# A change to a kernel

A Trainium2 kernel in Tile for eight cores. Each change is traced through the code before it is run; then its result is given, and at the end why.

## The inputs

From the reference program:

~~~python
D_MODEL = 1024
BATCH = 1
SEQ = 1024
DEPTH = 1
CHUNK = 64
HEAD_DIM = 64
A_Q_HEADS = 8
A_KV_HEADS = 2
A_GROUP = A_Q_HEADS // A_KV_HEADS
A_WINDOW = 128
A_BAND = A_WINDOW // CHUNK
B_HEADS = 8
B_LEFT_CHUNKS = 8
B_BAND = B_LEFT_CHUNKS + 1
B_REL_CLIP = 256
T5_BUCKETS = 32
T5_MAX_DIST = 128
D_FF = 4 * D_MODEL
EPS = 1e-6
SCALE = HEAD_DIM ** -0.5
NEG = -1e30
A_Q_W = A_Q_HEADS * HEAD_DIM
A_KV_W = A_KV_HEADS * HEAD_DIM
B_W = B_HEADS * HEAD_DIM
MIX_W = A_Q_W + B_W
IN_W = A_Q_W + 2 * A_KV_W + 3 * B_W
kernel_name = "hybrid_swa_sink_chunked_relbias_block"
_drawn_inputs = setup_float32
def setup_float32(seed: int = 0) -> dict:
    key = jax.random.key(0)
    ks = jax.random.split(key, 14)
    f32 = jnp.float32
    nrm = lambda k, shp, sc: jax.random.normal(k, shp, f32) * sc
    return {
        "x": nrm(ks[0], (BATCH, SEQ, D_MODEL), 1.0),
        "w_in": nrm(ks[1], (DEPTH, D_MODEL, IN_W), D_MODEL ** -0.5),
        "b_in": nrm(ks[2], (DEPTH, IN_W), 0.02),
        "w_out": nrm(ks[3], (DEPTH, MIX_W, D_MODEL), MIX_W ** -0.5),
        "sinks": nrm(ks[4], (DEPTH, A_Q_HEADS), 0.5),
        "t5_bias": nrm(ks[5], (T5_BUCKETS, A_Q_HEADS), 0.2),
        "rel_table": nrm(ks[6], (DEPTH, 2 * B_REL_CLIP + 1, B_HEADS), 0.2),
        "g_pre_mix": 1.0 + nrm(ks[7], (DEPTH, D_MODEL), 0.05),
        "g_post_mix": 1.0 + nrm(ks[8], (DEPTH, D_MODEL), 0.05),
        "g_pre_mlp": 1.0 + nrm(ks[9], (DEPTH, D_MODEL), 0.05),
        "g_post_mlp": 1.0 + nrm(ks[10], (DEPTH, D_MODEL), 0.05),
        "w_up": nrm(ks[11], (DEPTH, D_MODEL, D_FF), D_MODEL ** -0.5),
        "w_down": nrm(ks[12], (DEPTH, D_FF, D_MODEL), D_FF ** -0.5),
    }
def setup_float32(seed=0):
    import zlib
    import numpy as np
    out = dict(_drawn_inputs(seed))
    spreads = {}
    factors = {'sinks': 8.0}
    for name, (base, spread) in spreads.items():
        noise = np.random.default_rng([zlib.crc32(name.encode()), seed]).standard_normal(out[name].shape)
        drawn = base * np.exp(spread * noise) if base else spread * noise
        out[name] = __import__('jax').numpy.asarray(drawn.astype(out[name].dtype))
    for name, factor in factors.items():
        out[name] = (out[name] * factor).astype(out[name].dtype)
    return out
def setup_inputs():
    return {k: jnp.asarray(v).astype(jnp.bfloat16) for k, v in setup_float32(0).items()}
~~~

## The kernel

This version passes the check below.

~~~python
from contextlib import ExitStack
import numpy as np
import ml_dtypes
import concourse.bass as bass
from concourse import mybir
from concourse.libnrt import PhysicalAddress, get_fabric
F32 = mybir.dt.float32
BF = mybir.dt.bfloat16
ACT = mybir.ActivationFunctionType
ALU = mybir.AluOpType
AX = ("core_a", "core_b", "hbm")
P = 128
NT = 8
EPS = 1e-6
NEG = -1e30
SEQ = """
dm0:b0 dm1:b1 dm16:b2 dm12:b3 dm14:b0 sq0 dm25:b1 dm15:b2 dm23:b3 sq1 rs0 pw0 dm21:b0 dm22:b1
xs0:xs0 sq2 dm8:b2 rs1 pw1 nT0:b3 gT:b0 mem sq3 emm:b1 ev0 dm17:b2 dm10:b2 gcp xs1:xs1 dm18:b3
dm6:b0 ecp bvm:b2 bT:b3 nT1:b0 rs3 wq4 wq6 dm7:b1 wq0 extA wq7 dm11:b1 wq3 bvc pw3 dm20:b1 wq2
dm4:b2 wq1 rs2 dm3:b1 wq5 pw2 xs3:xs0 dm2:b2 tbm:b1 ev1 nT3:b2 xs2:xs1 Qm0:b0 tbc wk7 wk5 wk2 wk6
dm19:b1 wk1 wk4 sq4 nT2:b1 wk0 wk3 bcp ev3 Vm0:b3 Qe0 rs4 ev2 pw4 sq6 Km0:b2 Ve0 xs4:xs0 sq7 rs6
tam:b0 nT4:b1 pw6 tac Qm1:b3 Ke0 xs6:xs1 sq5 rs7 ev4 pw7 S0:S0 nT6:b0 M0:sc0 Qe1 Vm1:b2 rs5 ev6 pw5
E0:pp0 xs7:xs0 S1:S1 xs5:xs1 Km1:b1 Ve1 M1:sc1 PT0:b3 Ke1 nT5:b0 PE0:pT0 E1:pp1 S3:S0 ev5 PV0:b2
nT7:b1 M3:sc0 OA0:ob0 Km2:b3 OB0 ev7 E3:pp0 PT1:b0 OT0 S2:S1 PE1:pT1 g2T:b1 MX0 PV1:b0 Ke2 M2:sc1
PT3:b2 OA1:ob1 Qm2:b3 OB1 PE3:pT0 E2:pp1 g2c OT1 PV3:b2 MX1 Vm3:b1 OA3:ob0 Qe2 OB3 PT2:b0 Ve3 OT3
S5:S0 PE2:pT1 S4:S1 M5:sc0 PV2:b3 Qm3:b1 OA2:ob1 OB2 MX3 E5:pp0 M4:sc1 OT2 xoT:b0 Vm2:b2 MX2 xoc
E4:pp1 sendA xg PT5:b3 Km3:b0 Qe3 Ve2 PE5:pT0 PT4:b1 Ke3 dm9:b2 PE4:pT1 PV5:b3 S7:S0 OA5:ob0 OB5
so1A:b0 M7:sc0 S6:S1 qa1A OT5 E7:pp0 so0A:b2 M6:sc1 PV4:b1 gg1A qa0A MX5 E6:pp1 yg1A PT7:b3 gg0A
ss1A:b0 yg0A ts1A PE7:pT0 dm5:b2 OA4:ob1 pw1_A PT6:b0 OB4 dg1A OT4 PV7:b2 PE6:pT1 rb1A:b3 OA7:ob0
OB7 MX4 PV6:b0 rh1A OT7 dm24:b1 OA6:ob1 OB6 MX7 dm13:b1 rh2A OT6 MX6 upA0:u0 re1A sendB re2A sq2A
upA2:u1 rlA0 usA0 so1B:b2 rlA2 usA2 so0B:b1 qa1B gg1B yg1B ss2A:b0 qa0B xtA:b3 ts2A gg0B ss1B:b2 xeA
ev2A upA3:u0 yg0B ts1B pw1_B dg1B rb1B:b0 rlA3 upA1:u1 rh1B usA3 rh2B re1B upB3:u0 rlA1 re2B usA1
sq2B upB0:u1 rlB3 usB3 upB1:u0 rlB0 usB0 dnA0 rlB1 usB1 upB2:u1 dnA1 rlB2 usB2 dnA3 dnA4 dnA2
dnB0:b3:b1 dnA5 dnB3 dnB5 dnA6 dnB4 dnA7 dnB2 fq1A fq0A fe1A fe0A fsA:b2 ft1A:b0 fmA dnB1 f21A fpA
fo1A ft0A:b2 dnB6 f20A fo0A fzA xtB:b0 fq0B dnB7 xeB fe0B ft0B:b2 fq1B ss2B:b0 f20B fe1B fsB:b2 ts2B
ev2B ft1B:b0 fmB fpB f21B fo1B fo0B fz1B fz0B
""".split()
def input_shard_spec():
    return {
        "sinks": (None, AX),
        "t5_bias": (None, AX),
        "rel_table": (None, None, AX),
    }
def _t5_onehot():
    starts = [0, 1, 2, 3, 4, 5, 6, 7, 8, 12, 16, 23, 32, 46, 64, 91]
    m = np.zeros((32, 448), np.float32)
    for i in range(319):
        rel = i - 191
        n = abs(rel)
        b = max(j for j in range(16) if starts[j] <= n)
        m[b + (16 if rel > 0 else 0), i] = 1.0
    m[2, 320:448] = 1.0
    return m.astype(ml_dtypes.bfloat16)
def _dst(arm, rank):
    base = arm.logical - arm.logical % 8
    n0 = arm.pa.phys - arm.pa.phys % 8
    for k in range(n0, n0 + 8):
        pa = PhysicalAddress.from_phys(k, node_id=arm.pa.node_id)
        if pa.to_logical() == base + rank:
            mask = get_fabric().get_dma_mask(arm.pa.rid, int(arm.pa.se_id), pa.rid, int(pa.se_id))
            return dict(pid=pa.pnc, routing_id=pa.rid, dma_engine_mask=mask)
    raise AssertionError
def _fused(arm, sem, pairs):
    far_mask, far, near = 0, [], []
    for rank, src, dst in pairs:
        d = _dst(arm, rank)
        end = bass.Dst(dst, rid=d["routing_id"], pnc=d["pid"], write_sem=sem.sem)
        if d["dma_engine_mask"] == 0xFFFF:
            near.append(([src], [end]))
        else:
            far_mask = d["dma_engine_mask"]
            far.append(([src], [end]))
    return [bass.RemoteDMATransfer(dma_engine_mask=far_mask, pieces=far),
            bass.RemoteDMATransfer(dma_engine_mask=0xFFFF ^ far_mask, pieces=near)]
def kernel(tc, ins, outs):
    nc = tc.nc
    x, w_in, b_in, w_out = ins["x"], ins["w_in"], ins["b_in"], ins["w_out"]
    w_up, w_down = ins["w_up"], ins["w_down"]
    out = outs[0]
    PSUM = bass.MemoryType.PSUM
    with tc.manual_schedule(), ExitStack() as es:
        cst = es.enter_context(tc.tile_pool(name="cst", bufs=1))
        wts = es.enter_context(tc.tile_pool(name="wts", bufs=1))
        dram = es.enter_context(tc.tile_pool(name="dram", bufs=1, space=bass.MemoryType.DRAM))
        mix_recv = [cst.tile([P, 8, 64], BF, name=f"mix_recv{s}") for s in range(2)]
        c1 = ExitStack()
        cc = c1.enter_context(tc.collective(
            replica_groups=[list(range(8))], shared_outs=[m[:] for m in mix_recv], sems=2))
        x_sb = wts.tile([P, NT, 1024], BF, name="x_sb")
        w_out_sb = wts.tile([P, 8, 1024], BF, name="w_out_sb")
        w_up_sb = wts.tile([P, 8, 4096], BF, name="w_up_sb")
        w_dn_a = wts.tile([P, 16, 1024], BF, name="w_dn_a")
        st = es.enter_context(tc.tile_pool(name="st", bufs=1))
        ea = ExitStack()
        att = ea.enter_context(tc.tile_pool(name="att", bufs=1))
        wk = ea.enter_context(tc.tile_pool(name="wk", bufs=2))
        chain = []
        SYNC = mybir.DependencyInfo(mybir.DependencyClass.Sync, mybir.DependencyReason.DATA)
        def load(dst, src, window=4):
            d = nc.sync.dma_start(out=dst, in_=src)
            if len(chain) >= window:
                tc.add_manual_dep(d.ins, chain[-window].ins.name, SYNC, reason="load window")
            chain.append(d)
        t5c = cst.tile([32, 1], BF, name="t5c")
        oneh = cst.tile([32, 448], BF, name="oneh")
        idf_d = nc.inline_tensor(np.concatenate(
            [np.eye(P, dtype=np.float32), np.eye(P, dtype=np.float32)[::-1]], 1).astype(ml_dtypes.bfloat16), name="idf_c")
        oneh_d = nc.inline_tensor(_t5_onehot(), name="oneh_c")
        idf = cst.tile([P, 2 * P], BF, name="idf")
        ident, flip = idf[:, 0:P], idf[:, P:2 * P]
        xr = x[0, :, :].rearrange("(t p) d -> p t d", p=P)
        grow = cst.tile([8, P], BF, name="grow")
        grow2 = cst.tile([16, P], BF, name="grow2")
        rel = ins["rel_table"]
        padB = dram.tile([1, 512], BF, name="padB")
        r0 = rel[0, 0:1, :]
        TR = cst.tile([P, 576], BF, name="TR")
        mhalf = cst.tile([P, 2], F32, name="mhalf")
        nc.vector.memset(mhalf[:], -0.5)
        warm = cst.tile([P, 1], F32, name="warm")
        w_sb = att.tile([P, 8, 384], BF, name="w_sb")
        wir = w_in[0, :, :].rearrange("(k p) c -> p k c", p=P)
        wdst = w_sb[:, :, 128:384].rearrange("p k (a c) -> p k a c", a=2)
        bi = b_in[0, :]
        gb3 = cst.tile([3, P + 1], BF, name="gb3")
        nc.vector.memset(gb3[:], 0.0)
        x1T = [cst.tile([P, 4, 2, 64], BF, name=f"x1T{s}") for s in range(2)]
        zed = x1T[0][:].rearrange("p j h q -> p (j h q)")
        nc.vector.memset(zed, 0.0)
        load(x_sb[:, 0, :], xr[:, 0, :], 7)
        nc.scalar.dma_start(out=x_sb[:, 1, :], in_=xr[:, 1, :])
        load(idf[:], idf_d[:, :], 7)
        load(x_sb[:, 2, :], xr[:, 2, :], 7)
        nc.gpsimd.dma_start(out=x_sb[:, 3, :], in_=xr[:, 3, :])
        nc.gpsimd.dma_start(out=padB[:, 128:512], in_=rel[0, 0:384, :].rearrange("a b -> b a"))
        nc.gpsimd.dma_start(out=padB[0, 0:128].unsqueeze(1), in_=bass.AP(r0.tensor, r0.offset, [[0, 128], [1, 1]]))
        nc.gpsimd.dma_start(out=gb3[2:3, P:P + 1], in_=ins["sinks"][:, :])
        nc.scalar.activation(warm[:], mhalf[:, 0:1], ACT.Exp)
        nc.scalar.dma_start(out=t5c[:], in_=ins["t5_bias"][:, :])
        nc.scalar.dma_start(out=oneh[:], in_=oneh_d[:, :])
        nc.scalar.dma_start(out=grow[:], in_=ins["g_pre_mix"][0, :].rearrange("(k p) -> k p", p=P))
        pid = nc.sync.partition_id()
        c_q, c_k = pid * 64, (pid // 4) * 64
        for a in range(2):
            load(w_sb[:, :, a * 64:(a + 1) * 64], wir[:, :, bass.ds(c_q + a * 768, 64)], 7)
        load(gb3[0:1, 0:P].rearrange("o (a c) -> o a c", a=2),
             bi[0:1536].rearrange("(o a c) -> o a c", o=1, a=2)[:, :, bass.ds(c_q, 64)], 7)
        load(gb3[1:3, 0:64], bi[512:768].rearrange("(a c) -> a c", a=2)[:, bass.ds(c_k, 64)], 7)
        load(gb3[1:3, 64:128], bi[1280:2304].rearrange("(a c) -> a c", a=2)[:, bass.ds(c_q, 64)], 7)
        for a in range(2):
            load(wdst[:, :, a, 0:64], wir[:, :, bass.ds(c_k + 512 + a * 128, 64)], 7)
        pa_ = padB[:, :]
        load(TR[:, 0:384], bass.AP(pa_.tensor, pa_.offset + 1, [[1, P], [1, 384]]), 7)
        for a in range(2):
            load(wdst[:, :, a, 64:128], wir[:, :, bass.ds(c_q + 1280 + a * 512, 64)], 7)
        onesb = cst.tile([P, 1], BF, name="onesb")
        nc.vector.memset(onesb[:], 1.0)
        onesf = cst.tile([64, P], F32, name="onesf")
        nc.vector.memset(onesf[:], 1.0)
        xoT = cst.tile([P, 8, P], BF, name="xoT")
        hT = [cst.tile([P, 8, 64], BF, name=f"hT{s}") for s in range(2)]
        ps = es.enter_context(tc.tile_pool(name="ps", bufs=1, space=PSUM))
        esS = ExitStack()
        B = [ps.tile([P, 512], F32, name=f"B{i}") for i in range(4)]
        psS = esS.enter_context(tc.tile_pool(name="psS", bufs=1, space=PSUM))
        SB = [psS.tile([P, 1024], F32, name=f"SB{i}") for i in range(2)]
        xT = att.tile([P, 8, 1024], BF, name="xT")
        QA = att.tile([P, 1024], BF, name="QA")
        QB = att.tile([P, 1024], BF, name="QB")
        KT = att.tile([P, 1024], BF, name="KT")
        V = att.tile([P, NT, P], BF, name="V")
        mixT = [att.tile([P, 4 * P], BF, name=f"mixT{s}") for s in range(2)]
        scs = [att.tile([P, 897], F32, name=f"sc{i}") for i in range(2)]
        pps = [att.tile([P, 897], BF, name=f"pp{i}") for i in range(2)]
        xss = [att.tile([P, 1024], BF, name=f"xs{i}") for i in range(2)]
        pTs = [att.tile([P, 7, P], BF, name=f"pT{i}") for i in range(2)]
        obs = [att.tile([P, P], BF, name=f"ob{i}") for i in range(2)]
        e_sb = mixT[1][0:1, 0:320]
        x_own = x_sb[:, 0, :]
        ss = cst.tile([P, NT], F32, name="ss")
        rs0 = cst.tile([P, NT], F32, name="rs0")
        gv = cst.tile([P, 16], F32, name="gv")
        gv2 = cst.tile([P, 16], F32, name="gv2")
        g12 = cst.tile([P, 8], F32, name="g12")
        bq8 = cst.tile([P, 1], F32, name="bq8")
        bvb = cst.tile([P, P], BF, name="bvb")
        nsnk = cst.tile([P, 1], F32, name="nsnk")
        TB = cst.tile([P, 640], BF, name="TB")
        TA = cst.tile([P, 192], BF, name="TA")
        extA = dram.tile([1, 320], BF, name="extA")
        slot = {}
        def bank():
            return B[slot["b"][0]]
        def bank16():
            return bank()[:].bitcast(BF)
        def emm():
            keep["e"] = bank()
            nc.tensor.matmul(keep["e"][0:1, 0:320], t5c[:, :], oneh[:, 0:320], start=True, stop=True)
        def ecp():
            nc.vector.tensor_copy(e_sb, keep["e"][0:1, 0:320])
        def ext():
            nc.gpsimd.dma_start(out=extA[:, :], in_=e_sb)
            ea_ = extA[:, :]
            for t in range(4, NT):
                load(x_sb[:, t, :], xr[:, t, :], 6)
                if t == 5:
                    load(TR[:, 384:576], bass.AP(ea_.tensor, ea_.offset, [[1, P], [1, 192]]), 6)
            wo = w_out[0, :, :].rearrange("(b r p) d -> b p r d", b=2, p=64)
            wu = w_up[0, :, :].rearrange("(k p) f -> p k f", p=P)
            for b in range(2):
                for r in range(0, 8, 2):
                    load(w_out_sb[b * 64:(b + 1) * 64, r:r + 2, :], wo[b][:, r:r + 2, :])
            for i, g in enumerate(("g_post_mix", "g_pre_mlp")):
                load(grow2[i * 8:(i + 1) * 8, :], ins[g][0, :].rearrange("(k p) -> k p", p=P), 6)
            for a in range(2):
                load(x_own[a * 64:(a + 1) * 64, :], x[0, bass.ds(pid * 64 + a * 512, 64), :], 6)
            for g in range(4):
                for k in range(8):
                    load(w_up_sb[:, k, g * 1024:(g + 1) * 1024], wu[:, k, g * 1024:(g + 1) * 1024], 5)
            for k in range(16):
                load(w_dn_a[:, k, :], wd[:, k, :])
        wd = w_down[0, :, :].rearrange("(k p) d -> p k d", p=P)
        keep = {}
        def gT():
            keep["g"] = bank()[:, 0:4].bitcast(BF)
            nc.tensor.transpose(keep["g"], grow[:], idf[0:8, 0:8])
        def gcp():
            nc.vector.tensor_copy(gv[:, 0:8], keep["g"])
        def bT():
            keep["b3"] = bank()[:, 0:2].bitcast(BF)[:, 0:3]
            nc.tensor.transpose(keep["b3"], gb3[:, 0:P], idf[0:3, 0:3])
        def bcp():
            nc.vector.tensor_copy(gv[:, 8:11], keep["b3"])
            nc.vector.tensor_scalar(bq8[:], gv[:, 8:9], 0.125, None, ALU.mult)
        def g2T():
            keep["g2"] = bank()[:, 0:8].bitcast(BF)
            nc.tensor.transpose(keep["g2"], grow2[:], idf[0:16, 0:16])
        def g2c():
            nc.vector.tensor_copy(gv2[:], keep["g2"])
            nc.vector.tensor_tensor(g12[:], gv2[:, 0:8], gv2[:, 8:16], ALU.mult)
        def bvm():
            keep["bv"] = bank()
            nc.tensor.matmul(keep["bv"][:, 0:P + 1], oneh[0:3, 320:448], gb3[:], start=True, stop=True)
        def bvc():
            nc.vector.tensor_copy(bvb[:], keep["bv"][:, 0:P])
            nc.vector.tensor_scalar(nsnk[:], keep["bv"][:, P:P + 1], -1.0, None, ALU.mult)
        def tbm():
            keep["tb"] = bank()
            nc.tensor.matmul(keep["tb"][:, 0:384], flip, TR[:, 0:384], start=True, stop=True)
        def tbc():
            nc.vector.tensor_copy(TB[:, 256:640], keep["tb"][:, 0:384])
            nc.vector.tensor_copy(TB[:, 0:256], TB[:, 256:257].broadcast_to([P, 256]))
            nc.vector.memset(TB[0:64, 576:640], NEG)
            nc.vector.memset(TB[64:128, 0:64], NEG)
        def tam():
            keep["ta"] = bank()
            nc.tensor.matmul(keep["ta"][:, 0:192], flip, TR[:, 384:576], start=True, stop=True)
        def tac():
            nc.vector.tensor_copy(TA[:], keep["ta"][:, 0:192])
            nc.vector.memset(TA[0:64, 128:192], NEG)
            nc.vector.memset(TA[64:128, 0:64], NEG)
            for i in range(2):
                nc.vector.tensor_copy(scs[i][:, 896:897], nsnk[:])
        def mem():
            nc.gpsimd.memset(QA[64:128, :], 0.0)
            nc.gpsimd.memset(QB[0:64, :], 0.0)
            for i in range(2):
                nc.gpsimd.memset(pps[i][:, 640:704], 0.0)
        def wq(k):
            nc.vector.tensor_scalar(w_sb[:, k, 0:128], w_sb[:, k, 0:128], gv[:, k:k + 1], None, ALU.mult)
        def wk_(k):
            if k < 5:
                nc.vector.tensor_scalar(w_sb[:, k, 128:384], w_sb[:, k, 128:384], gv[:, k:k + 1], None, ALU.mult)
            else:
                nc.scalar.activation(w_sb[:, k, 128:384], w_sb[:, k, 128:384], ACT.Copy, scale=gv[:, k:k + 1])
        def sq(t):
            junk = wk.tile([P, 1024], BF, name="junk", bufs=1)
            nc.scalar.activation(junk[:], x_sb[:, t, :], ACT.Square, accum_out=ss[:, t:t + 1])
        def rs(t):
            nc.vector.tensor_scalar(rs0[:, t:t + 1], ss[:, t:t + 1], 1.0 / 1024, EPS, ALU.mult, ALU.add)
        def pw(t):
            nc.gpsimd.tensor_tensor(rs0[:, t:t + 1], rs0[:, t:t + 1], mhalf[:, 0:1], ALU.pow)
        def xs(t):
            keep["xs", t] = xss[slot["xs"][0]]
            nc.vector.tensor_scalar(keep["xs", t][:], x_sb[:, t, :], rs0[:, t:t + 1], None, ALU.mult)
        def nT(t):
            keep["nT", t] = bank16()
            for k in range(8):
                nc.tensor.transpose(keep["nT", t][:, k * P:(k + 1) * P], keep["xs", t][:, k * P:(k + 1) * P], ident)
        def ev(t):
            nc.vector.tensor_copy(xT[:, :, t * P:(t + 1) * P],
                                  keep["nT", t].rearrange("p (k q) -> p k q", k=8))
        def Qm(g):
            keep["Q", g] = bank()[:, 0:256]
            for k in range(8):
                nc.tensor.matmul(keep["Q", g], w_sb[:, k, 0:128], xT[:, k, g * 256:(g + 1) * 256],
                                 start=k == 0, stop=k == 7)
        def Qe(g):
            sl, pq = slice(g * 256, (g + 1) * 256), keep["Q", g]
            nc.scalar.activation(QA[0:64, sl], pq[0:64, :], ACT.Identity, bias=bq8[0:64, :], scale=0.125)
            nc.scalar.activation(QB[64:128, sl], pq[64:128, :], ACT.Identity, bias=bq8[64:128, :], scale=0.125)
        def Km(g):
            keep["K", g] = bank()[:, 0:256]
            for k in range(8):
                nc.tensor.matmul(keep["K", g], w_sb[:, k, 128:256], xT[:, k, g * 256:(g + 1) * 256],
                                 start=k == 0, stop=k == 7)
        def Ke(g):
            nc.scalar.activation(KT[:, g * 256:(g + 1) * 256], keep["K", g], ACT.Identity, bias=gv[:, 9:10])
        def Vm(g):
            keep["V", g] = bank()[:, 0:256]
            for i in range(2):
                t = 2 * g + i
                for k in range(8):
                    nc.tensor.matmul(keep["V", g][:, i * P:(i + 1) * P], xT[:, k, t * P:(t + 1) * P],
                                     w_sb[:, k, 256:384], start=k == 0, stop=k == 7)
        def Ve(g):
            nc.vector.tensor_tensor(V[:, 2 * g:2 * g + 2, :], keep["V", g].rearrange("p (i c) -> p i c", i=2),
                                    bvb[:].unsqueeze(1).broadcast_to([P, 2, P]), ALU.add)
        def S_(t):
            nk = min(t + 1, 5)
            o, k0 = (5 - nk) * P, (t - nk + 1) * P
            tok = slice(t * P, (t + 1) * P)
            S = keep["S", t] = SB[slot["S"][0]]
            if o < 512:
                nc.tensor.matmul(S[:, o:512], QB[:, tok], KT[:, k0:k0 + 512 - o], start=True, stop=True)
            nc.tensor.matmul(S[:, 512:640], QB[:, tok], KT[:, tok], start=True, stop=True)
            a0 = 704 if t > 0 else 768
            nc.tensor.matmul(S[:, a0:896], QA[:, tok], KT[:, t * P - (768 - a0):(t + 1) * P], start=True, stop=True)
            keep["o", t] = (nk, o, a0)
        def M_(t):
            nk, o, a0 = keep["o", t]
            S, sc = keep["S", t], scs[slot["sc"][0]]
            nm = wk.tile([P, 2], F32, name="nm", bufs=4)
            nc.vector.tensor_tensor_reduce(sc[:, o:640], S[:, o:640], TB[:, o:640], -1.0, 1e38,
                                           ALU.add, ALU.min, nm[:, 0:1])
            nc.vector.tensor_tensor_reduce(sc[:, a0:896], S[:, a0:896], TA[:, a0 - 704:192], -1.0, nsnk[:],
                                           ALU.add, ALU.min, nm[:, 1:2])
            keep["M", t] = (sc, nm)
        def E_(t):
            nk, o, a0 = keep["o", t]
            sc, nm = keep["M", t]
            pp = pps[slot["pp"][0]]
            r = wk.tile([P, 2], F32, name="rsum", bufs=4)
            nc.scalar.activation(pp[:, o:640], sc[:, o:640], ACT.Exp, bias=nm[:, 0:1], scale=-1.0, accum_out=r[:, 0:1])
            nc.scalar.activation(pp[:, a0:897], sc[:, a0:897], ACT.Exp, bias=nm[:, 1:2], scale=-1.0,
                                 accum_out=r[:, 1:2])
            keep["E", t] = (pp, r)
        def PT(t):
            nk, o, a0 = keep["o", t]
            pp = keep["E", t][0]
            tp = keep["PT", t] = bank16().rearrange("p (j q) -> p j q", j=8)
            for j in list(range(5 - nk, 5)) + ([5, 6] if t > 0 else [6]):
                nc.tensor.transpose(tp[:, j, :], pp[:, j * P:(j + 1) * P], ident)
        def PE_(t):
            nk = keep["o", t][0]
            tp, pT = keep["PT", t], pTs[slot["pT"][0]]
            if t > 0:
                nc.vector.tensor_copy(pT[:, 5 - nk:7, :], tp[:, 5 - nk:7, :])
            else:
                nc.vector.tensor_copy(pT[:, 4, :], tp[:, 4, :])
                nc.vector.tensor_copy(pT[:, 6, :], tp[:, 6, :])
            rr = wk.tile([P, 2], F32, name="rr", bufs=4)
            nc.vector.reciprocal(rr[:], keep["E", t][1][:])
            keep["pT", t] = (pT, rr)
        def PV(t):
            nk = keep["o", t][0]
            pT = keep["pT", t][0]
            po = keep["po", t] = bank()
            if t > 0:
                nc.tensor.matmul(po[:, 0:64], pT[:, 5, :], V[:, t - 1, 0:64], start=True, stop=False)
            nc.tensor.matmul(po[:, 0:64], pT[:, 6, :], V[:, t, 0:64], start=t == 0, stop=True)
            for j in range(5 - nk, 5):
                nc.tensor.matmul(po[:, 64:128], pT[:, j, :], V[:, t - 4 + j, 64:128], start=j == 5 - nk, stop=j == 4)
        def OA(t):
            if "ob" in slot:
                keep["ob", t] = obs[slot["ob"][0]]
            nc.scalar.activation(keep["ob", t][:, 0:64], keep["po", t][:, 0:64], ACT.Copy,
                                 scale=keep["pT", t][1][:, 1:2])
        def OB(t):
            nc.scalar.activation(keep["ob", t][:, 64:128], keep["po", t][:, 64:128], ACT.Copy,
                                 scale=keep["pT", t][1][:, 0:1])
        def OT(t):
            nc.tensor.transpose(keep["po", t][:, 128:192].bitcast(BF), keep["ob", t][:], ident)
        def MX(t):
            nc.vector.tensor_copy(mixT[t // 4][:, (t % 4) * P:(t % 4 + 1) * P],
                                  keep["po", t][:, 128:192].bitcast(BF))
        def send(s):
            for arm in tc.SwitchCoreId([mybir.EngineType.Pool], n=128):
                me = arm.logical % 8
                cc.remote_dma_fused(_fused(arm, cc.sems[s], [
                    (r, mixT[s][:, r * 64:(r + 1) * 64], mix_recv[s][:, me, :]) for r in range(8)]))
            cc.wait_inc(cc.sems[s], 64, acquire=[mix_recv[s][:]])
            if s == 1:
                c1.close()
        def xoT_():
            keep["xo"] = bank16()
            for k in range(8):
                nc.tensor.transpose(keep["xo"][:, k * P:(k + 1) * P], x_own[:, k * P:(k + 1) * P], ident)
        def xoc():
            nc.vector.tensor_copy(xoT[:], keep["xo"].rearrange("p (k q) -> p k q", k=8))
        def bcol(c):
            return c.unsqueeze(2).broadcast_to([P, c.shape[1], 64])
        ygs = [st.tile([P, 8, 64], F32, name=f"yg_{s}") for s in range(2)]
        ghs = [st.tile([P, 8, 64], F32, name=f"gh_{s}") for s in range(2)]
        sqs = [st.tile([P, 8, 64], BF, name=f"sq_{s}") for s in range(2)]
        rv = [st.tile([64, 1], F32, name=f"rv_{s}") for s in range(2)]
        dgs = [st.tile([64, 64], F32, name=f"dg_{s}") for s in range(2)]
        v2 = [st.tile([P, 2], F32, name=f"v2_{s}") for s in range(2)]
        xres = [st.tile([P, 512], BF, name=f"xr{i}") for i in range(2)]
        xgT = x_sb[:, 1, :].rearrange("p (k q) -> p k q", k=8)
        def xg():
            nc.vector.tensor_tensor(xgT, xoT[:], gv2[:, 8:16].unsqueeze(2).broadcast_to([P, 8, P]), ALU.mult)
        def so(s, h):
            y = keep["y", s, h] = bank()[:, 0:256].rearrange("p (m q) -> p m q", m=4)
            for m in range(4):
                c = (4 * h + m) * P
                for r in range(8):
                    nc.tensor.matmul(y[:, m, :], w_out_sb[:, r, c:c + P], mix_recv[s][:, r, :],
                                     start=r == 0, stop=r == 7)
        def qa(s, h):
            nc.scalar.activation(sqs[s][:, 4 * h:4 * h + 4, :], keep["y", s, h], ACT.Square)
        def gg(s, h):
            nc.vector.tensor_tensor(ghs[s][:, 4 * h:4 * h + 4, :], keep["y", s, h], bcol(g12[:, 4 * h:4 * h + 4]), ALU.mult)
        def yg(s, h):
            nc.vector.tensor_tensor(ygs[s][:, 4 * h:4 * h + 4, :], keep["y", s, h], bcol(gv2[:, 4 * h:4 * h + 4]), ALU.mult)
        def ss1(s):
            z = keep["z", s] = bank()
            for m in range(8):
                nc.tensor.matmul(z[0:64, 0:1], sqs[s][:, m, :], onesb[:], start=m == 0, stop=m == 7)
        def ts1(s):
            nc.vector.tensor_scalar(rv[s][:], keep["z", s][0:64, 0:1], 1.0 / 1024, EPS, ALU.mult, ALU.add)
        def pw1(s):
            nc.gpsimd.tensor_tensor(rv[s][:], rv[s][:], mhalf[0:64, 0:1], ALU.pow)
        def dg1(s):
            nc.vector.tensor_scalar(dgs[s][:], idf[0:64, 0:64], rv[s][:], None, ALU.mult)
        def rb1(s):
            keep["R", s] = bank()
            nc.tensor.matmul(keep["R", s][:, 0:64], onesf[:], dgs[s][:], start=True, stop=True)
        def R(s):
            return keep["R", s][:, 0:64].unsqueeze(1).broadcast_to([P, 8, 64])
        def rh1(s):
            nc.vector.tensor_tensor(ghs[s][:], ghs[s][:], R(s), ALU.mult)
        def rh2(s):
            nc.vector.tensor_tensor(hT[s][:], ghs[s][:], xgT[:, :, s * 64:(s + 1) * 64], ALU.add)
        def re1(s):
            nc.vector.tensor_tensor(ygs[s][:], ygs[s][:], R(s), ALU.mult)
        def re2(s):
            nc.vector.tensor_tensor(x1T[s][:].rearrange("p j h q -> p h j q"),
                                    ygs[s][:].rearrange("p (h j) q -> p h j q", h=2),
                                    xoT[:, :, s * 64:(s + 1) * 64].rearrange("p (h j) q -> p h j q", h=2), ALU.add)
        def sq2(s):
            nc.scalar.activation(sqs[s][:].rearrange("p m q -> p (m q)"), x1T[s][:].rearrange("p j h q -> p (j h q)"),
                                 ACT.Square)
        def ssum(z, sq):
            for h in range(2):
                for m in range(8):
                    nc.tensor.matmul(z[h * 64:(h + 1) * 64, 0:1], sq[:, m, :], onesb[:], start=m == 0, stop=m == 7)
        def ss2(s):
            keep["z2", s] = bank()
            ssum(keep["z2", s], sqs[s])
        def ts2(s):
            nc.vector.tensor_scalar(v2[s][:, 0:1], keep["z2", s][:, 0:1], 1.0 / 1024, EPS, ALU.mult, ALU.add)
        def ev2(s):
            nc.vector.scalar_tensor_tensor(v2[s][:, 1:2], v2[s][:, 0:1], EPS, v2[s][:, 0:1], ALU.mult, ALU.mult)
        late = {}
        def open_late():
            ea.close()
            esS.close()
            psL = es.enter_context(tc.tile_pool(name="psL", bufs=1, space=PSUM))
            late["u"] = [psL.tile([P, 512], F32, name=f"u{i}") for i in range(2)]
            late["ya"] = [psL.tile([P, 512], F32, name=f"ya{i}") for i in range(2)]
            mp = es.enter_context(tc.tile_pool(name="mp", bufs=1))
            late["mp"] = mp
            late["w_dn_b"] = mp.tile([P, 16, 1024], BF, name="w_dn_b")
            for k in range(16, 32):
                load(late["w_dn_b"][:, k - 16, :], wd[:, k, :])
            late["gb"] = mp.tile([P, 512], BF, name="gb")
            for a in range(2):
                nc.sync.dma_start(out=late["gb"][a * 64:(a + 1) * 64, :],
                                  in_=ins["g_post_mlp"][0, a * 512:(a + 1) * 512].partition_broadcast(64))
            late["ye"] = [mp.tile([P, 4, 2, 64], BF, name=f"ye{i}") for i in range(2)]
            late["sq"] = [mp.tile([P, 8, 64], BF, name=f"fsq{i}") for i in range(2)]
            late["t2"] = [w_out_sb[:, i, :].bitcast(F32) for i in range(2)]
            late["ob"] = [mp.tile([P, 512], BF, name="obA"), [mp.tile([P, 256], BF, name=f"obB{b}") for b in range(2)]]
            late["r3"] = [mp.tile([P, 1], F32, name=f"r3_{i}") for i in range(2)]
            late["uT"] = mp.tile([P, 32, P], BF, name="uT")
            late["ur"] = [mp.tile([P, 8, 64], F32, name=f"ur{i}") for i in range(2)]
        def up(s, g):
            if not late:
                open_late()
            u = keep["u", s, g] = late["u"][slot["u"][0]][:].rearrange("p (f q) -> p f q", f=8)
            keep["ur", s, g] = late["ur"][slot["u"][0]]
            for f in range(8):
                for k in range(8):
                    c = (g * 8 + f) * P
                    nc.tensor.matmul(u[:, f, :], w_up_sb[:, k, c:c + P], hT[s][:, k, :], start=k == 0, stop=k == 7)
        def rl(s, g):
            nc.scalar.activation(keep["ur", s, g][:], keep["u", s, g], ACT.Relu)
        def us(s, g):
            ur = keep["ur", s, g]
            nc.vector.tensor_tensor(late["uT"][:, g * 8:(g + 1) * 8, s * 64:(s + 1) * 64], ur[:], ur[:], ALU.mult)
        def dn(s, c):
            if c == 0:
                d = [i[:] for i in late["ya"]] if s == 0 else [B[i][:] for i in slot["b"]]
                keep["d", s] = [i[:, 0:256].rearrange("p (h j q) -> p h j q", h=2, j=2) for i in d]
            if s == 0 or c < 6:
                ks, js = range(4 * c, 4 * c + 4), range(4)
            else:
                ks, js = range(24, 32), range(2 * (c - 6), 2 * (c - 5))
            for k in ks:
                w = w_dn_a[:, k, :] if k < 16 else late["w_dn_b"][:, k - 16, :]
                for h in range(2):
                    for j in js:
                        m = 4 * h + j
                        nc.tensor.matmul(keep["d", s][j // 2][:, h, j % 2, :], w[:, m * P:(m + 1) * P],
                                         late["uT"][:, k, s * 64:(s + 1) * 64],
                                         start=k == 0 and m in (0, 2), stop=k == 31, skip_group_check=True)
        def xt(s):
            keep["xt", s] = bank()[:].bitcast(BF)[:, 0:512]
            for j in range(4):
                nc.tensor.transpose(keep["xt", s][:, j * P:(j + 1) * P], x1T[s][:, j, :, :].rearrange("p h q -> p (h q)"), ident)
        def xe(s):
            nc.scalar.copy(xres[s][:], keep["xt", s])
        def fq(s, b):
            nc.scalar.activation(late["sq"][s][:, 4 * b:4 * b + 4, :].rearrange("p (h j) q -> p h j q", h=2),
                                 keep["d", s][b], ACT.Square)
        def fe(s, b):
            nc.vector.tensor_copy(late["ye"][s][:, 2 * b:2 * b + 2, :, :].rearrange("p j h q -> p h j q"), keep["d", s][b])
        def ft(s, b):
            t = keep["ft", s, b] = bank()[:].bitcast(BF)[:, 0:256]
            for j in range(2):
                nc.tensor.transpose(t[:, j * P:(j + 1) * P],
                                    late["ye"][s][:, 2 * b + j, :, :].rearrange("p h q -> p (h q)"), ident)
        def fs(s):
            keep["fs", s] = bank()
            ssum(keep["fs", s], late["sq"][s])
        def f2(s, b):
            c = slice(b * 256, (b + 1) * 256)
            nc.vector.tensor_tensor(late["t2"][s][:, c], keep["ft", s, b], late["gb"][:, c], ALU.mult)
        def fm(s):
            nc.vector.tensor_scalar(late["r3"][s][:], keep["fs", s][:, 0:1], 1.0 / 1024, v2[s][:, 1:2], ALU.mult, ALU.add)
        def fp(s):
            nc.gpsimd.tensor_tensor(late["r3"][s][:], late["r3"][s][:], mhalf[:, 0:1], ALU.pow)
        def fo(s, b):
            c = slice(b * 256, (b + 1) * 256)
            nc.vector.scalar_tensor_tensor(late["ob"][0][:, c] if s == 0 else late["ob"][1][b][:], late["t2"][s][:, c], late["r3"][s][:], xres[s][:, c],
                                           ALU.mult, ALU.add)
        gather = [x_sb[:, :, 0:512], x_sb[:, :, 512:768], x_sb[:, :, 768:1024]]
        def fz(i):
            if "cc" not in late:
                late["cc"] = es.enter_context(tc.collective(
                    replica_groups=[list(range(8))], shared_outs=[x_sb[:]], sems=3))
            c = late["cc"]
            src = late["ob"][0] if i == 0 else late["ob"][1][i - 1]
            for arm in tc.SwitchCoreId([mybir.EngineType.Pool], n=128):
                c.remote_dma(gather[i][:, arm.logical % 8, :], src[:], remote_sem=c.sems[i], **_dst(arm, 0))
        def stores(i, engines):
            c = late["cc"]
            for arm in tc.SwitchCoreId([mybir.EngineType.Pool], n=128):
                if arm.logical % 8 == 0:
                    c.wait_inc(c.sems[i], 96, acquire=[gather[i]])
            outr = out[0, min(i, 1) * 512:(min(i, 1) + 1) * 512, :].rearrange("(r q) (h c) -> h q r c", q=64, h=2)
            if i > 0:
                outr = outr[:, :, :, (i - 1) * 256:i * 256]
            for h in range(2):
                engines[h].dma_start(out=outr[h], in_=gather[i][h * 64:(h + 1) * 64, :, :])
        def fzA():
            fz(0)
            stores(0, (nc.sync, nc.sync))
        def dm(_):
            nc.tensor.matmul(bank()[:], zed[:, 0:P], zed, start=True, stop=True)
        one = dict(emm=emm, ecp=ecp, extA=ext, gT=gT, gcp=gcp, g2T=g2T, g2c=g2c, bvm=bvm, bvc=bvc, tbm=tbm, tbc=tbc,
                   tam=tam, tac=tac, mem=mem, xoT=xoT_, xoc=xoc, xg=xg, bT=bT, bcp=bcp, fzA=fzA, fz0B=lambda: fz(1), fz1B=lambda: fz(2), sendA=lambda: send(0), sendB=lambda: send(1))
        num = dict(sq=sq, rs=rs, pw=pw, xs=xs, nT=nT, ev=ev, wq=wq, wk=wk_, Qm=Qm, Qe=Qe, Km=Km, Ke=Ke, Vm=Vm, Ve=Ve,
                   S=S_, M=M_, E=E_, PT=PT, PE=PE_, PV=PV, OA=OA, OB=OB, OT=OT, MX=MX)
        strm = dict(ss1=ss1, ts1=ts1, pw1_=pw1, dg1=dg1, rb1=rb1, rh1=rh1, rh2=rh2, re1=re1, re2=re2, sq2=sq2,
                    ss2=ss2, ts2=ts2, ev2=ev2, xt=xt, xe=xe, fs=fs, fm=fm, fp=fp)
        half = dict(so=so, qa=qa, gg=gg, yg=yg, fq=fq, fe=fe, ft=ft, f2=f2, fo=fo)
        mlp = dict(up=up, rl=rl, us=us, dn=dn)
        for item in SEQ:
            name, *slots = item.split(":")
            slot.clear()
            for a in slots:
                slot.setdefault(a[:-1], []).append(int(a[-1]))
            if name.startswith("dm"):
                dm(name)
            elif name in one:
                one[name]()
            elif name[:-1] in num:
                num[name[:-1]](int(name[-1]))
            elif name[:-2] in half and name[-2] in "01":
                half[name[:-2]]("AB".index(name[-1]), int(name[-2]))
            elif name[:-1] in strm:
                strm[name[:-1]]("AB".index(name[-1]))
            else:
                mlp[name[:-2]]("AB".index(name[-2]), int(name[-1]))
        stores(1, (nc.sync, nc.scalar))
        stores(2, (nc.sync, nc.scalar))
~~~

## The check

Each version is built for the chip and then run in the instruction-level simulator with its race detector on. The run must end, and the outputs must be finite and agree with the reference within bounds. A version can fail by a data race, a semaphore race, a deadlock, NaN or inf, wrong values, a read of memory that it has not written, or a refusal by the build. The simulator fills memory that was never written with NaN and refuses most reads of bytes that still belong to an earlier tile. Tile gives a tile its slot at its first write; tiles of one tag take their slots in the order in which the code first writes them, while other ready work may be reordered; a deadlock over slots is found when the kernel is built. The race detector takes semaphore waits and drains, with what follows from them, as order. Queue order serves between TensorE's matmuls and transposes, except in the row-tile case below; on another engine it does not order a compute instruction's write after an earlier compute instruction's read, whatever the distance. It also counts as data races, when nothing orders them, two engines on one PSUM bank and 32-partition quadrant, reads included; two matmuls from different row tiles of one tiling mode into one bank and quadrant; and two Pool instructions in which different Q7 cores both read or both write the same 16 partitions, the cores being counted from each operand's start partition. A wait on an engine's compute instruction covers its earlier compute instructions. Most reads of SBUF or PSUM bytes last written under another tensor's name are refused, padding included.

## Change 1, to the kernel above

~~~diff
--- before.py
+++ after.py
@@ -134,6 +134,8 @@
         nc.gpsimd.dma_start(out=x_sb[:, 3, :], in_=xr[:, 3, :])
         nc.gpsimd.dma_start(out=padB[:, 128:512], in_=rel[0, 0:384, :].rearrange("a b -> b a"))
         nc.gpsimd.dma_start(out=padB[0, 0:128].unsqueeze(1), in_=bass.AP(r0.tensor, r0.offset, [[0, 128], [1, 1]]))
+        for i, g in enumerate(("g_post_mix", "g_pre_mlp")):
+            nc.gpsimd.dma_start(out=grow2[i * 8:(i + 1) * 8, :], in_=ins[g][0, :].rearrange("(k p) -> k p", p=P))
         nc.gpsimd.dma_start(out=gb3[2:3, P:P + 1], in_=ins["sinks"][:, :])
         nc.scalar.activation(warm[:], mhalf[:, 0:1], ACT.Exp)
         nc.scalar.dma_start(out=t5c[:], in_=ins["t5_bias"][:, :])
@@ -203,17 +205,14 @@
             ea_ = extA[:, :]
             for t in range(4, NT):
                 load(x_sb[:, t, :], xr[:, t, :], 6)
-                if t == 5:
-                    load(TR[:, 384:576], bass.AP(ea_.tensor, ea_.offset, [[1, P], [1, 192]]), 6)
+            load(TR[:, 384:576], bass.AP(ea_.tensor, ea_.offset, [[1, P], [1, 192]]), 6)
+            for a in range(2):
+                load(x_own[a * 64:(a + 1) * 64, :], x[0, bass.ds(pid * 64 + a * 512, 64), :], 6)
             wo = w_out[0, :, :].rearrange("(b r p) d -> b p r d", b=2, p=64)
             wu = w_up[0, :, :].rearrange("(k p) f -> p k f", p=P)
             for b in range(2):
                 for r in range(0, 8, 2):
                     load(w_out_sb[b * 64:(b + 1) * 64, r:r + 2, :], wo[b][:, r:r + 2, :])
-            for i, g in enumerate(("g_post_mix", "g_pre_mlp")):
-                load(grow2[i * 8:(i + 1) * 8, :], ins[g][0, :].rearrange("(k p) -> k p", p=P), 6)
-            for a in range(2):
-                load(x_own[a * 64:(a + 1) * 64, :], x[0, bass.ds(pid * 64 + a * 512, 64), :], 6)
             for g in range(4):
                 for k in range(8):
                     load(w_up_sb[:, k, g * 1024:(g + 1) * 1024], wu[:, k, g * 1024:(g + 1) * 1024], 5)
@@ -546,31 +545,38 @@
             nc.vector.scalar_tensor_tensor(late["ob"][0][:, c] if s == 0 else late["ob"][1][b][:], late["t2"][s][:, c], late["r3"][s][:], xres[s][:, c],
                                            ALU.mult, ALU.add)
         gather = [x_sb[:, :, 0:512], x_sb[:, :, 512:768], x_sb[:, :, 768:1024]]
-        def fz(i):
+        def fz(ids):
             if "cc" not in late:
                 late["cc"] = es.enter_context(tc.collective(
                     replica_groups=[list(range(8))], shared_outs=[x_sb[:]], sems=3))
             c = late["cc"]
+            for arm in tc.SwitchCoreId([mybir.EngineType.Pool], n=128):
+                me = arm.logical % 8
+                for i in ids:
+                    src = late["ob"][0] if i == 0 else late["ob"][1][i - 1]
+                    c.remote_dma(gather[i][:, me, :], src[:], remote_sem=c.sems[i], **_dst(arm, 0 if me else 1))
+        def view(i):
+            v = out[0, min(i, 1) * 512:(min(i, 1) + 1) * 512, :].rearrange("(r q) (h c) -> h q r c", q=64, h=2)
+            return v if i == 0 else v[:, :, :, (i - 1) * 256:i * 256]
+        def own(i, eng):
             src = late["ob"][0] if i == 0 else late["ob"][1][i - 1]
-            for arm in tc.SwitchCoreId([mybir.EngineType.Pool], n=128):
-                c.remote_dma(gather[i][:, arm.logical % 8, :], src[:], remote_sem=c.sems[i], **_dst(arm, 0))
+            for h in range(2):
+                eng.dma_start(out=view(i)[h, :, 0, :], in_=src[h * 64:(h + 1) * 64, :])
         def stores(i, engines):
             c = late["cc"]
             for arm in tc.SwitchCoreId([mybir.EngineType.Pool], n=128):
                 if arm.logical % 8 == 0:
-                    c.wait_inc(c.sems[i], 96, acquire=[gather[i]])
-            outr = out[0, min(i, 1) * 512:(min(i, 1) + 1) * 512, :].rearrange("(r q) (h c) -> h q r c", q=64, h=2)
-            if i > 0:
-                outr = outr[:, :, :, (i - 1) * 256:i * 256]
+                    c.wait_inc(c.sems[i], 80, acquire=[gather[i]])
             for h in range(2):
-                engines[h].dma_start(out=outr[h], in_=gather[i][h * 64:(h + 1) * 64, :, :])
+                engines[h].dma_start(out=view(i)[h, :, 1:8, :], in_=gather[i][h * 64:(h + 1) * 64, 1:8, :])
         def fzA():
-            fz(0)
+            fz([0])
+            own(0, nc.sync)
             stores(0, (nc.sync, nc.sync))
         def dm(_):
             nc.tensor.matmul(bank()[:], zed[:, 0:P], zed, start=True, stop=True)
         one = dict(emm=emm, ecp=ecp, extA=ext, gT=gT, gcp=gcp, g2T=g2T, g2c=g2c, bvm=bvm, bvc=bvc, tbm=tbm, tbc=tbc,
-                   tam=tam, tac=tac, mem=mem, xoT=xoT_, xoc=xoc, xg=xg, bT=bT, bcp=bcp, fzA=fzA, fz0B=lambda: fz(1), fz1B=lambda: fz(2), sendA=lambda: send(0), sendB=lambda: send(1))
+                   tam=tam, tac=tac, mem=mem, xoT=xoT_, xoc=xoc, xg=xg, bT=bT, bcp=bcp, fzA=fzA, fz0B=lambda: None, fz1B=lambda: fz([1, 2]), sendA=lambda: send(0), sendB=lambda: send(1))
         num = dict(sq=sq, rs=rs, pw=pw, xs=xs, nT=nT, ev=ev, wq=wq, wk=wk_, Qm=Qm, Qe=Qe, Km=Km, Ke=Ke, Vm=Vm, Ve=Ve,
                    S=S_, M=M_, E=E_, PT=PT, PE=PE_, PV=PV, OA=OA, OB=OB, OT=OT, MX=MX)
         strm = dict(ss1=ss1, ts1=ts1, pw1_=pw1, dg1=dg1, rb1=rb1, rh1=rh1, rh2=rh2, re1=re1, re2=re2, sq2=sq2,
@@ -594,5 +600,7 @@
                 strm[name[:-1]]("AB".index(name[-1]))
             else:
                 mlp[name[:-2]]("AB".index(name[-2]), int(name[-1]))
+        own(1, nc.scalar)
+        own(2, nc.scalar)
         stores(1, (nc.sync, nc.scalar))
         stores(2, (nc.sync, nc.scalar))
~~~

### Trace

1. Hunks in order.
   - Early loads: `grow2` [16,128] is filled by two `nc.gpsimd.dma_start`, ahead of the sinks load.
   - `ext`: the load of `TR[:, 384:576]` moves behind x tiles 4 to 7. The two `x_own` loads move ahead of `w_out_sb`. The old `grow2` loads go.
   - `fz(ids)`: several sends per arm. Rank 0 now targets rank 1, the others rank 0. Touches `gather[i][:, me, :]` and `c.sems[i]`.
   - `view`, `own`: each core stores its own `ob` tiles to row block 0 of `out`.
   - `stores`: the wait goes from 96 to 80, and only blocks 1:8 are stored.
   - `fzA` gains `own(0, nc.sync)`. `fz0B` does nothing, `fz1B` sends 1 and 2. The tail gains `own(1)` and `own(2)` on the scalar queue.

2. `grow2`. The source `ins[g][0, :]` of 1024 becomes [8,128]. The targets are rows 0:8 and 8:16, so all 16 rows that `g2T` transposes are written. Writer and reader use the same tile name. Both copies are plain bf16 into SBUF, which the GpSimd queue may issue. No earlier instruction touches `grow2`, so these DMAs wait for no data. `g2T` comes far later in SEQ and Tile adds its semaphore. The next DMA on that queue, sinks into `gb3[2:3, P:P+1]`, still follows only the memset. Closed.

3. `TR`. `ext` first issues `nc.gpsimd.dma_start(out=extA[:, :], in_=e_sb)`, then x tiles 4, 5, 6, 7, then `TR[:, 384:576]`. Could the sync queue block on something behind it? `extA` waits for `ecp`, which waits for `emm`, fed by `t5c` and `oneh` from the scalar queue. None waits for a sync load issued later. `tam` sits after `extA` in SEQ and reads exactly `TR[:, 384:576]`; `nT4`, after `tam`, needs x tile 4, loaded before `TR`. No cycle.

4. `x_own` is `x_sb[:, 0, :]`, so the earlier load overwrites the first x tile. Who still needs the old tile? `sq(0)` and `xs(0)` read it, and `sq0` and `xs0:xs0` stand well before `extA` in SEQ. `nT0` reads the scaled copy in `xss`. The write waits for those two readers, and they depend on x tile 0, `ss` and `pw0`, all earlier. The loads cover partitions 0:64 from rows pid*64 and 64:128 from rows pid*64+512, as before. `xoT` comes after. The window of 6, then 4 for `w_out_sb`, points only to earlier chain entries. Closed.

5. How many increments should rank 0 see? The old total was 96 from eight senders. `_fused` splits the engines into `far_mask` and `0xFFFF ^ far_mask`, and one piece from each of the eight senders gives 64. A far mask of 8 engines fits that. With full masks of 16, 16a + 8b = 96 and a + b = 8 give a = 4, b = 4. A chip has two dies of four cores, which fits. The send of rank 0 to itself is a near one, 16. The remaining total is 96 − 16 = 80: three near sends of 16 and four far sends of 8. `wait_inc(c.sems[i], 80, ...)` equals the whole count, so no partial arrival can satisfy it. The Trainium skill's DMA page warns that intermediate values say nothing about which bytes landed; 80 is not intermediate. Each i has its own semaphore. Closed.

6. Sends. For `fz([0])`, me = 0 writes `gather[0][:, 0, :]` on rank 1, me = 3 writes block 3 on rank 0, me = 7 block 7. Source [128,512] matches [128,512]. For `fz([1, 2])` the sources are [128,256] and the targets [128,256]. SEQ ends with `fo1B fo0B fz1B fz0B`, so both `obB0` and `obB1` are written before `fz1B` reads them. Turning `fz0B` into nothing loses no send.

7. What does the arrival on rank 1 meet there? It writes `x_sb[:, 0, :]` there, columns 0:512, 512:768 and 768:1024 for i = 0, 1, 2. Rank 1 skips `wait_inc`, because only `arm.logical % 8 == 0` waits. Its stores read `gather[i][h * 64:(h + 1) * 64, 1:8, :]`, so block 0 is never read after the collective opens. The bytes are disjoint. Earlier, rank 1 reads block 0 in `xoT_`. The collective names `shared_outs=[x_sb[:]]` over the group of eight, so senders wait for the peers' ready signals; `cc` in `send` relies on the same signal to write into every peer. `rh2` reads of `x_sb[:, 1, :]` precede it also. No data race is visible.

8. Is the semaphore on rank 1 a hazard? It gets 16 on each of three semaphores, and no wait there consumes them. A wait that these could satisfy wrongly does not exist: `c.sems[i]` is waited only on rank 0, whose semaphores receive only the seven sends. What the exit of the collective does with unconsumed counts, whether it clears or checks them, is not printed. An unordered clear would be a semaphore race, but no printed line shows one. This stays as the residual risk.

9. Ranks 2 to 7 receive nothing and store stale blocks 1:8 of `x_sb`, finite and written under that name. Before the change they did likewise for all eight blocks, so only rank 0's output can be the one compared.

10. `own`. `view(0)` has shape [2,64,8,512]; `[h, :, 0, :]` is [64,512], against `src[h*64:(h+1)*64, :]` of [64,512]. For i = 1 and 2 the last dimension is 256 on both sides, with columns 0:256 and 256:512 within each half. The partition halves carry h, as in `gather`. Row block 0 of each token half belongs to rank 0: rows 0:64 and 512:576, matching its `x_own` rows. So rank 0 stores its own result there, and `stores` writes blocks 1:8 as [64,7,512] or [64,7,256]. Together all eight blocks are covered once and the DRAM ranges are disjoint.

11. Order of `own` against its producers: `own(0, nc.sync)` follows `fo1A` and `fo0A`; `own(1)` and `own(2)` follow `fo1B` and `fo0B`. Nothing rewrites `obA`, `obB0` or `obB1`. The remote send and the store both only read them. No race.

12. Could the ranks wait in a ring? Rank 0's Pool waits at 80 for sems[0] before its later `fpB`. The seven senders need their own A half and the peers' ready signals, and rank 0's precedes the wait. Rank 0 sends to rank 1 before waiting, and rank 1 signals ready on opening the same collective. Both `send` exchanges are complete by then. No cycle.

13. Weighing: counts, blocks, shapes and load order all close. The riskiest new access is rank 0's write into rank 1's `x_sb[:, 0, :]`, closed for data by `gather[i][h * 64:(h + 1) * 64, 1:8, :]`. The counts that nobody waits for on rank 1 remain the only open matter, and no printed line turns them into a failure. The forecast is a pass, with a semaphore race as the likeliest alternative.

Verdict before the run: it passes the check (chance of passing: 70 in 100).

### Result

The version failed with a semaphore race.

~~~text
concourse.bass_interp.WorkerRaceCondition: Worker process crashed during simulation: 2 (exit code 1)
Worker 2 raised bass_rust.SemaphoreRace: core 0 (I-2390) increments semaphore 103:collective_2_88 from 0 to 16 but is not ordered after Pool (I-6138), which cleared it: on hardware the increment may land before that and be discarded.
~~~

## Trying a fix

Step 8 left this open: core 0's I-2390 adds 16 on `collective_2_88`, through `_dst(arm, 0 if me else 1)`, likely on rank 1. Rank 1 announces none of it, so Pool's clear I-6138 stays unordered. Rank 1 must announce 16 on each of its three semaphores.

~~~diff
--- before.py
+++ after.py
@@ -566,6 +566,7 @@
             c = late["cc"]
             for arm in tc.SwitchCoreId([mybir.EngineType.Pool], n=128):
-                if arm.logical % 8 == 0:
-                    c.wait_inc(c.sems[i], 80, acquire=[gather[i]])
+                me = arm.logical % 8
+                if me < 2:
+                    c.wait_inc(c.sems[i], 16 if me else 80, acquire=[gather[i]])
             for h in range(2):
                 engines[h].dma_start(out=view(i)[h, :, 1:8, :], in_=gather[i][h * 64:(h + 1) * 64, 1:8, :])
~~~

Rank 1's 16 is now announced, and the join pads it by 64 instead of 80, so its waits for 80 need the increment from rank 0, and a later clear follows it. Rank 0 sends without needing anything from rank 1's stores, so no ring forms. The main risk is that I-6138 is a clear at the opening which no ready signal covers; then the announcement may not order it. Chance of passing: 72 in 100.

The patched version passed the check.

The run confirms that announcing rank 0's 16 on rank 1 removes the race; the patched version was not run on a chip. That I-6138 is a closing clear remains unproven. The patch cures the fault and keeps every part of the change. Rank 1's stores of blocks 1:8, whose wait the padding alone met before, now also wait for rank 0's send.

## Why change 1 failed

An increment must be ordered with the clear of its semaphore, as the message says, and at the end of a Tile kernel every announced count is waited for. On rank 1 the join's padding met the whole wait by itself, so no wait there covered rank 0's send. Before the change rank 0 was the one receiver, and it announced the full 96, its own send included.

On a chip (not run) nothing on rank 1 waits for this count and its stores skip block 0, so no printed line shows a wrong result; the message does warn of a discarded increment.

The trace in hindsight. Step 8 went wrong. It saw that rank 1 "gets 16 on each of three semaphores, and no wait there consumes them", then tested only whether some wait could be met wrongly, and left the clear as a "residual risk". The printed `if arm.logical % 8 == 0:` beside `_dst(arm, 0 if me else 1)` already gave two receivers, ranks 0 and 1, but one announcer.

Step 12 is also false: "Rank 0's Pool waits at 80" is not so, since `wait_inc` by default executes nothing and holds no engine. Steps 7 and 8 are wrong that only rank 0 waits on `c.sems[i]`: the stores stand after the join of the arms, so on every core they wait for the largest announced count, 80, and the join pads the cores whose arm announced less.

Step 5's arithmetic stands: 4 × 16 + 4 × 8 = 96, less 16 is 80, and the patched version keeps 80 on rank 0. Step 9's view that only rank 0's output can be the compared one is an inference.

To carry over. When a remote send is pointed at a different core, list every receiver of each semaphore and check that something there orders each increment with the clear of the semaphore. Announcing the count that arrives gives that order, and a receiver needs it even if it never reads the data.
